# A change to a kernel

A Trainium2 kernel in raw Bass. Each change is traced through the code before it is run; then its result is given, and at the end why.

## The inputs

From the reference program:

~~~python
D_MODEL = 1024
BATCH = 1
SEQ = 512
DEPTH = 2
DEC_BATCH = 8
DEC_SEQ = 8
PAST_LEN = 2048
PAGE_SIZE = 128
D_MIX = D_MODEL
RET_HEADS = 4
RET_DK = D_MIX // 2 // RET_HEADS
RET_DV = RET_DK
RET_WIDTH = RET_HEADS * RET_DV
RET_CHUNK = 128
MLA_HEADS = 4
MLA_NOPE = 128
MLA_ROPE = 64
MLA_DV = (D_MIX - RET_WIDTH) // MLA_HEADS
MLA_WIDTH = MLA_HEADS * MLA_DV
Q_RANK = 384
KV_RANK = 256
MLA_SCALE = (MLA_NOPE + MLA_ROPE) ** -0.5
ATTN_BLOCK = 128
ROPE_BASE = 10000.0
EPS = 1e-6
GN_EPS = 1e-5
NEG_INF = -1e30
IN_COLS = 2 * RET_HEADS * RET_DK + 2 * RET_WIDTH + Q_RANK + KV_RANK + MLA_ROPE + MLA_WIDTH
kernel_name = "hymba_retention_mla_decode_step"
_drawn_inputs = setup_inputs
def setup_inputs(seed: int = 0) -> dict:
    key = jax.random.key(seed)
    ks = jax.random.split(key, 24)
    f32 = jnp.float32
    n_pages = PAST_LEN // PAGE_SIZE
    n_used = DEC_BATCH * n_pages
    n_pool = n_used + n_used // 4
    def nrm(k, shape, scale):
        return jax.random.normal(k, shape, f32) * scale
    def gain(k, n):
        return 1.0 + 0.02 * jax.random.normal(k, (DEPTH, n), f32)
    page_table = jax.random.permutation(ks[0], n_pool)[:n_used].reshape(DEC_BATCH, n_pages).astype(jnp.int32)
    return {
        "x_prompt": nrm(ks[1], (BATCH, SEQ, D_MODEL), 1.0),
        "x_sample": nrm(ks[2], (DEC_BATCH, DEC_SEQ, D_MODEL), 1.0),
        "cache_ckv": nrm(ks[3], (DEPTH, n_pool, PAGE_SIZE, KV_RANK), 1.0),
        "cache_kpe": nrm(ks[4], (DEPTH, n_pool, PAGE_SIZE, MLA_ROPE), 1.0),
        "state_ret": nrm(ks[5], (DEPTH, DEC_BATCH, RET_HEADS, RET_DK, RET_DV), 0.5),
        "page_table": page_table,
        "norm_w": gain(ks[6], D_MODEL),
        "w_in": nrm(ks[7], (DEPTH, D_MODEL, IN_COLS), D_MODEL ** -0.5),
        "q_a_norm_w": gain(ks[8], Q_RANK),
        "w_qb": nrm(ks[9], (DEPTH, Q_RANK, MLA_HEADS * (MLA_NOPE + MLA_ROPE)), Q_RANK ** -0.5),
        "qn_w": gain(ks[10], MLA_NOPE),
        "qp_w": gain(ks[11], MLA_ROPE),
        "kv_a_norm_w": gain(ks[12], KV_RANK),
        "kp_w": gain(ks[13], MLA_ROPE),
        "w_kb": nrm(ks[14], (DEPTH, KV_RANK, MLA_HEADS * MLA_NOPE), KV_RANK ** -0.5),
        "kn_w": gain(ks[15], MLA_NOPE),
        "w_vb": nrm(ks[16], (DEPTH, KV_RANK, MLA_HEADS * MLA_DV), KV_RANK ** -0.5),
        "ret_gn_w": gain(ks[17], RET_WIDTH),
        "w_out": nrm(ks[18], (DEPTH, D_MIX, D_MODEL), D_MIX ** -0.5),
    }
def setup_inputs(seed=0):
    import zlib
    import numpy as np
    out = dict(_drawn_inputs(seed))
    spreads = {}
    factors = {'cache_ckv': 2.788,
     'cache_kpe': 5.388,
     'q_a_norm_w': 8.0,
     'qn_w': 8.0,
     'qp_w': 8.0,
     'kv_a_norm_w': 2.865,
     'kp_w': 2.754,
     'kn_w': 8.0,
     'ret_gn_w': 4.887}
    for name, (base, spread) in spreads.items():
        noise = np.random.default_rng([zlib.crc32(name.encode()), seed]).standard_normal(out[name].shape)
        drawn = base * np.exp(spread * noise) if base else spread * noise
        out[name] = __import__('jax').numpy.asarray(drawn.astype(out[name].dtype))
    for name, factor in factors.items():
        out[name] = (out[name] * factor).astype(out[name].dtype)
    return out
~~~

## The kernel

This version passes the check below. Parts that the changes do not touch are left out, as marked.

~~~python
import numpy as np
import concourse.bass as bass
from concourse import mybir
from concourse.alu_op_type import AluOpType as ALU
FP32 = mybir.dt.float32
FP32R = mybir.dt.float32r
INT32 = mybir.dt.int32
ACT = mybir.ActivationFunctionType
AX = mybir.AxisListType
P = 128
DEPTH, D, SEQ = 2, 1024, 512
NB, NT = 8, 8
PAGE, NPAGE, POOL = 128, 16, 160
H, DK = 4, 128
ROPE, QR, KVR = 64, 384, 256
# ... lines 16 to 20 left out
KC = KVR // P
QC = QR // P
HW = H * DK
# ... lines 24 to 34 left out
PAIRS = NPAGE // 2
HALF = NPAGE // 2
QUARTERS = 4
QPAGES = NPAGE // QUARTERS
KT = NPAGE + 1
HQ = H * NT
# ... lines 41 to 44 left out
def constants():
# ... lines 46 to 72 left out
    parts = [("ident", np.eye(P)), ("neg_half", np.full((P, 1), -0.5)), ("fold", fold), ("pick", pick), ("ones", np.ones((P, P))), ("causal", causal), ("future", future),
# ... lines 74 to 76 left out
    at, place_of, cols = 0, {}, []
# ... lines 78 to 84 left out
def build(nc, x_prompt, x_sample, cache_ckv, cache_kpe, state_ret, page_table, norm_w, w_in, q_a_norm_w,
# ... lines 86 to 100 left out
    ident, ones, neg_half = const_view("ident"), const_view("ones"), const_view("neg_half")
# ... lines 102 to 133 left out
    KP_AT = S0_AT - 4 * NPAGE * ROPE
    HT_AT = END - 2 * 4 * DC * SEQ
    at = [HT_AT]
    hT_lo = place("hT_lo", [P, DC, SEQ], FP32R, at)
    hT_hi = place("hT_hi", [P, DC, SEQ], FP32R, at)
    at = [A0]
# ... lines 140 to 144 left out
    for par in range(2):
        w_hi.append(place(f"w_hi{par}", [P, DC, GW], FP32R, at))
        w_lo.append(place(f"w_lo{par}", [P, DC, GW], FP32R, at))
# ... lines 148 to 151 left out
    at = [NORM_AT]
# ... lines 153 to 159 left out
    at = [A0]
# ... lines 161 to 202 left out
    S = place("S", [P, H, DK], FP32, at)
# ... lines 204 to 221 left out
    at = [QT_AT]
# ... lines 223 to 225 left out
    at = [D0]
    assert NPAGE * KVR <= H * NB * DK
    ckv = [nc.alloc_sbuf_tensor_at("ckv0", [P, NPAGE, KVR], FP32, offset=S0_AT),
           place("ckv1", [P, NPAGE, KVR], FP32, at)]
    kp = [nc.alloc_sbuf_tensor_at("kp0", [P, NPAGE, ROPE], FP32, offset=KP_AT),
# ... lines 231 to 240 left out
    at = [W1_AT]
    cT_hi = place("cT_hi", [P, 2, 2 * KC, P], FP32R, at)
    cT_lo = place("cT_lo", [P, 2, 2 * KC, P], FP32R, at)
    ksq = place("ksq", [P, 2, 2, HQ + HW], FP32, at)
    nope = place("nope", [P, 2, NPAGE, HQ], FP32, at)
    rot = place("rot", [P, 2, NPAGE, HQ], FP32, at)
    kpT = place("kpT", [P, 2, P], FP32, at)
    assert at[0] <= W_END, (at[0], W_END)
    at = [W_END]
# ... lines 250 to 253 left out
    ps = nc.alloc_psum_tensor("ps", [P, 8, 512], FP32)
    layer_sems = []
    def sem(name, per_layer=True):
        s = nc.alloc_semaphore(name)
        if per_layer:
            layer_sems.append(s)
        return s
    NBLK = H * S_TILE
    TURN_AFTER = (-1, 1, 4, 8, 11)
    BANK = (1, 2, 3, 4, 6)
    X_BANKS = (0, 5, 7)
    Y_BANKS = (0, 5)
    OUT_ORDER = [(0, 0), (0, 1), (0, 2), (0, 3), (1, 0), (0, S_TILE), (1, 1), (1, 2), (1, 3), (1, S_TILE)] \
        + [(2, t) for t in range(TILES)]
    NTH = {gt: i + 1 for i, gt in enumerate(OUT_ORDER)}
    N_OUT = len(OUT_ORDER)
    LAST_TILES = (0, 1, 2, S_TILE, 3)
    def nth(g, t, L):
# ... lines 272 to 277 stand in the diff
    N_PAIR = NB * PAIRS
    W_PAR = (None, 1, 0)
    W0_AT_PAIR = (0, 2, 3)
    def mix_tile(k):
        return S_TILE if k == 0 else k - 1
    engines = ("tensor", "scalar", "vector", "gpsimd")
    fresh = sem("layer_counts_cleared", False)
    ident_in, const_in, pages_in = sem("identity_in", False), sem("const_in", False), sem("pages_in", False)
    x_in = [sem(f"x_in{t}", False) for t in range(TILES)]
    norm_in, norm_turned, norm_ok = sem("norm_w_in", False), sem("norm_w_turned", False), sem("norm_w_ready", False)
    wsmall_in, xold_in, s0_in, wout0_in, wout1_in = (sem(n) for n in
        ("wsmall_in", "xold_in", "s0_in", "wout0_in", "wout1_in"))
    raw_in = [sem(f"raw_in{k}") for k in range(4)]
    page_in = [sem(f"page_in{k}") for k in range(2 * QUARTERS)]
    out_done, state_out, x_out = sem("out_done"), sem("state_out"), sem("x_out", False)
    cleared = sem("cleared", False)
# ... lines 294 to 320 left out
    sc_ps, sc_max, p_ok, pT_ps, pT_kept, po_ps, po_ok = (sem(n) for n in
        ("attn_scores_in_psum", "attn_max_ready", "attn_probs_ready", "attn_probs_turned",
         "attn_probs_kept", "attn_out_in_psum", "attn_y_ready"))
    c_turned, c_hi_ok, c_lo_ok, kp_turned, kpT_ok, kk_ps, kk_sq, kk_kept, kk_ss, kk_rs = (sem(n) for n in
        ("page_latents_turned", "page_hi_kept", "page_lo_kept", "page_kpe_turned", "page_kpe_kept",
         "page_keys_in_psum", "page_keys_squared", "page_scores_kept", "page_keys_summed", "page_inv_root"))
    qs_ok, rp_ps, rp_kept, ds_ok, m1_ok, m1_turned, m2_ok, mb_ps, sh_ok, pr_ok = (sem(n) for n in
        ("sequence_queries_beside_w", "rotary_scores_in_psum", "rotary_scores_kept", "half_scores_ready",
         "max_over_tiles", "max_turned", "max_diagonal", "max_spread", "scores_shifted", "probs_ready"))
    den_ok, den_ps, pv_ps, pv_all, on_ok, ot_ps, pv_ok = (sem(n) for n in
        ("denominators_summed", "denominators_turned", "latents_attended_a_quarter", "latents_attended", "latents_divided",
         "attended_turned", "attended_kept"))
    dy_ps = sem("decode_v_in_psum")
    z_s_moved, out_s_moved = sem("z_sample_lo_moved"), sem("out_sample_lo_moved")
    y_ready, y_turned, y_hi, y_lo, out_ps, x_new = (sem(n) for n in
        ("y_ready", "y_turned", "y_hi_kept", "y_lo_kept", "out_in_psum", "x_new_ready"))
    running_sems = [out_done, state_out, wsmall_in, xold_in, wout0_in, wout1_in, w_hi_ok, w_lo_ok,
                    c_turned, c_hi_ok, c_lo_ok, kp_turned, kpT_ok, kk_ps, kk_sq, kk_kept, kk_ss, kk_rs,
                    qs_ok, rp_ps, rp_kept, ds_ok, m1_ok, m1_turned, m2_ok, mb_ps, sh_ok, pr_ok,
                    den_ok, den_ps, pv_ps, pv_all, on_ok, ot_ps, pv_ok, dy_ps,
                    y_ready, y_turned, y_hi, y_lo, out_ps, x_new, out_s_moved] + raw_in + page_in
    OUTS = 8
    X_OUTS = 6
# ... lines 344 to 349 stand in the diff
    def _(sp):
        yp_t = y_prompt[0].rearrange("(t p) d -> p t d", p=P)
        ys_t = y_sample.rearrange("b t d -> (b t) d")
        w_in_t = w_in.rearrange("l (c p) n -> l p c n", p=P)
        w_out_t = w_out.rearrange("l (c p) n -> l p c n", p=P)
        def spread(dst, src, l, n, done):
            row = src[l:l + 1, :] if isinstance(l, int) else src[bass.ds(l, 1), :]
            sp.dma_start(dst, row.to_broadcast((P, n))).then_inc(done, 16)
        def load_w_in(l):
            for k in range(4):
                sp.dma_start(raw[:, k, :, :], w_in_t[l][:, 2 * k:2 * k + 2, 0:GW]).then_inc(raw_in[k], 16)
        def load_small(l):
            spread(gn_b[:, :], ret_gn_w, l, HW, wsmall_in)
            spread(qa_b[:, :], q_a_norm_w, l, QR, wsmall_in)
            spread(kva_b[:, :], kv_a_norm_w, l, KVR, wsmall_in)
            spread(qp_b[:, :], qp_w, l, ROPE, wsmall_in)
# ... lines 366 to 381 left out
        for L in range(DEPTH):
# ... lines 383 to 410 left out
            def load_page(seq, b, n):
                v = sp.value_load(pages[0:1, seq * NPAGE + n:seq * NPAGE + n + 1] if isinstance(seq, int)
                                  else pages[0:1, bass.ds(seq * NPAGE + n, 1)], min_val=0, max_val=POOL - 1)
# ... lines 414 to 416 left out
            def load_seq(seq, b, wait, quarters=range(QUARTERS)):
                for k in quarters:
                    numbers = [load_page(seq, b, k * QPAGES + n) for n in range(QPAGES)]
                    if wait is not None:
                        sp.wait_ge(pv_ps, (wait + L * NB) * QUARTERS + (k + 1))
                    for n, v in enumerate(numbers):
                        sp.dma_start(kp[b][:, k * QPAGES + n, :], kpe_rows[bass.ds(v, 1), :, :]
                                     .rearrange("l p k -> (l p) k")).then_inc(page_in[QUARTERS * b + k], 16)
                        sp.dma_start(ckv[b][:, k * QPAGES + n, :], ckv_rows[bass.ds(v, 1), :, :]
                                     .rearrange("l p k -> (l p) k")).then_inc(page_in[QUARTERS * b + k], 16)
# ... lines 427 to 435 left out
            sp.wait_ge(po_ok, NBLK)
# ... lines 437 to 464 left out
            def store(g):
                cols = slice(OG[g], OG[g + 1])
# ... lines 467 to 487 left out
    def _(pe):
        def product(out, lhs, rhs, first, last):
            (a_hi, a_lo), (b_hi, b_lo) = lhs, rhs
            pe.matmul(out, a_hi, b_hi, start=first, stop=False)
            pe.matmul(out, a_hi, b_lo, start=False, stop=False)
            return pe.matmul(out, a_lo, b_hi, start=False, stop=last)
        def tile_products(out, t, w_h, w_l, chunks=range(DC), w0=None):
            for c in chunks:
# ... lines 496 to 500 left out
                else:
                    rows_t = slice(t * P, (t + 1) * P)
# ... lines 503 to 511 left out
        for L in range(DEPTH):
            def x_turn(t, l=L):
# ... lines 514 to 516 left out
                elif l == 0:
# ... lines 518 to 521 left out
                for half in range(2):
                    u = 2 * t + half
                    if u >= 3:
                        pe.wait_ge(x_lo, u - 2)
                    for c in range(4):
                        m = pe.transpose(ps[:, X_BANKS[u % 3], c * P:c * P + n], zc(t, c0 + (4 * half + c) * P, P),
                                         ident[0:n, 0:n])
# ... lines 529 to 543 left out
            if L == 0:
                x_turn(0)
                pe.wait_ge(norm_in, 16)
                pe.transpose(ps[:, 6, 0:DEPTH * DC], norm8[:, :], ident[0:DEPTH * DC, 0:DEPTH * DC])\
# ... lines 548 to 557 left out
            def latents(t):
# ... lines 559 to 564 left out
                for c in range(KC):
                    pe.transpose(ps[:, 0, c * P:c * P + n], zc(t, C_C + c * P, P), ident[0:n, 0:n])
                pe.transpose(ps[0:ROPE, 0, KC * P:KC * P + n], kpe[0:n, t, :], ident[0:n, 0:n])
                for c in range(QC):
                    m = pe.transpose(ps[:, 1, c * P:c * P + n], zc(t, C_QL + c * P, P), ident[0:n, 0:n])
# ... lines 570 to 581 left out
            def q_project(t):
# ... lines 583 to 587 left out
                for half in range(2):
                    for c in range(QC):
                        cols = slice(half * w, (half + 1) * w)
                        m = product(ps[0:n, half, 0:w], (ql_hi[:, t % 2, c, 0:n], ql_lo(t)[:, c, 0:n]),
# ... lines 592 to 604 left out
            def k_turn(t):
                pe.wait_ge(k_ok, t + 1)
                for h in range(H):
                    m = pe.transpose(ps[:, 2, h * P:(h + 1) * P], kn[:, h, :], ident)
                m.then_inc(k_turned, 1)
            def q_turn(t):
# ... lines 611 to 614 left out
                for h in range(H):
                    m = pe.transpose(ps[:, 5, h * P:h * P + n], qn[0:n, h, :], ident[0:n, 0:n])
                m.then_inc(q_turned, 1)
            def qp_turn(t):
# ... lines 619 to 624 left out
                for h in range(H):
                    m = pe.transpose(ps[0:ROPE, 2, h * P:h * P + n], qp[0:n, 1, h, :], ident[0:n, 0:n])
                m.then_inc(qp_turned, 1)
            def turn_wkb():
                pe.wait_ge(z_kept, (NG - 1) * TILES + S_TILE)
                for h in range(H):
                    for c in range(KC):
                        n = h * KC + c
                        m = pe.transpose(ps[:, 3 + n // 4, (n % 4) * P:(n % 4 + 1) * P],
                                         wkb[:, c, h * DK:(h + 1) * DK], ident)
# ... lines 635 to 655 left out
            def ret_turn(k):
# ... lines 657 to 666 left out
                for j in range(2 * H):
                    m = pe.transpose(ps[:, 6 + j // H, (j % H) * P:(j % H) * P + n], zc(t, j * DK, DK),
                                     ident[0:n, 0:n])
# ... lines 670 to 677 left out
            def step_read():
                pe.wait_ge(s0_in, 16 * H)
                pe.wait_ge(a_ok, 1)
                for half in range(2):
                    for h in range(H):
                        for g in range(GROUPS):
                            m = pe.matmul(ps[g * HQ:(g + 1) * HQ, 6 + half, h * DK:(h + 1) * DK],
                                          qkT[:, h, half * HQ:(half + 1) * HQ], S0[:, h, half * GROUPS + g, :],
                                          start=True, stop=True)
                m.then_inc(qs_ps, 1)
            def step_update(h):
# ... lines 689 to 692 left out
                for half in range(2):
                    toks = slice(half * HQ, (half + 1) * HQ)
                    m = pe.matmul(ps[:, 6 + half, :], z[toks, S_TILE, HW + h * DK:HW + (h + 1) * DK],
                                  vm[toks, :, :].rearrange("p b e -> p (b e)"), start=True, stop=True)
                m.then_inc(up_ps, 1)
            def ret_out(k):
# ... lines 699 to 705 left out
                if k == 0:
                    for half in range(2):
                        pe.matmul(ps[half * HQ:(half + 1) * HQ, 7, :], pick, read[:, half, :], start=True, stop=False)
# ... lines 709 to 720 left out
            def scores(n):
# ... lines 722 to 729 left out
                if n >= 2:
                    pe.wait_ge(po_ok, n - 1)
                keys = (i + 1) * P
                pe.matmul(ps[:, 3 + n % 2, 0:keys], qnT[:, i % 2, h, :], knT[:, h, 0:keys], start=True, stop=False)
                pe.matmul(ps[:, 3 + n % 2, 0:keys], qpT[:, i % 2, h, :], kpeT[:, 0:keys],
                          start=False, stop=True).then_inc(sc_ps, 1)
            def turn_probs(n):
# ... lines 737 to 743 left out
                for j in range(i + 1):
                    m = pe.transpose(ps[:, 5, j * P:(j + 1) * P], pr[:, n % 2, j * P:(j + 1) * P], ident)
# ... lines 746 to 755 left out
            S1 = L * NB
            def first_pages():
                pe.wait_ge(page_in[0], (1 + L * (NB // 2)) * (2 * QPAGES * 16))
                pe.wait_ge(s_ok, S_TILE)
                for j in range(2):
                    for c in range(KC):
                        m = pe.transpose(ps[:, 6, (2 * j + c) * P:(2 * j + c + 1) * P],
                                         ckv[0][:, j, c * P:(c + 1) * P], ident)
                m.then_inc(c_turned, 1)
            def first_rotary_keys():
                pe.wait_ge(r_norm, TILES)
                pe.transpose(ps[:, 7, 0:P], kp[0][:, 0:2, :].rearrange("p n k -> p (n k)"), ident)\
                    .then_inc(kp_turned, 1)
# ... lines 769 to 858 left out
            ret_turn(S_TILE)
            scores(13)
            ret_scores(S_TILE)
            turn_probs(12)
            ret_out(S_TILE)
            turn_probs(13)
            attend(12)
            attend(13)
            scores(14)
            scores(15)
            new_scores()
            turn_probs(14)
            first_pages()
            turn_probs(15)
            first_rotary_keys()
# ... lines 874 to 892 stand in the diff
                    pe.wait_ge(qs_ok, seq + 1)
                pe.wait_ge(c_lo_ok, n + 1)
                for j in tiles:
                    if not (first and q == 0):
                        pe.wait_ge(kk_kept, n * 2 + (j - 1))
                    elif j == 1:
                        pe.wait_ge(po_ok, NBLK)
                    for c in range(KC):
                        a = (cT_hi[:, par, 2 * j + c, :], cT_lo[:, par, 2 * j + c, :])
                        for k, (x, w) in enumerate(((a[0], wq_hi), (a[0], wq_lo), (a[1], wq_hi))):
                            for side in range(2):
                                w0 = b * HQ + side * CUT
                                m = pe.matmul(ps[:, 1 + 2 * j + side, 0:CUT], x, w[:, c, w0:w0 + CUT],
                                              start=c == 0 and k == 0, stop=c == KC - 1 and k == 2)
# ... lines 907 to 916 stand in the diff
            def tail_max_turn(s):
                pe.wait_ge(m1_ok, s + 1)
                pe.transpose(ps[:, 7, O_MT:O_MT + P], m1[:, :], ident).then_inc(m1_turned, 1)
            def tail_max_spread(s):
                pe.wait_ge(m2_ok, s + 1)
                pe.matmul(ps[:, 7, O_MB:O_MB + HQ], ones, mdiag[:, :], start=True, stop=True)\
                    .then_inc(mb_ps, 1)
            def tail_attend(s, b):
                pe.wait_ge(pr_ok, s + 1)
                for n in range(NPAGE):
                    g = n % GROUPS
                    m = pe.matmul(ps[g * HQ:(g + 1) * HQ, 7, O_PV:O_PV + KVR], Pr[:, b, n, :], ckv[b][:, n, :],
                                  start=n < GROUPS, stop=False)
                    if n % QPAGES == QPAGES - 1:
                        m.then_inc(pv_ps, 1)
                w = KVR // GROUPS
                for g in range(GROUPS):
                    cols = slice(g * w, (g + 1) * w)
                    pe.matmul(ps[g * HQ:(g + 1) * HQ, 7, O_PV + g * w:O_PV + (g + 1) * w], Pr[:, b, NPAGE, :],
                              c_new[:, cols], start=False, stop=True)
            def tail_den(s):
                pe.wait_ge(den_ok, s + 1)
                pe.matmul(ps[:, 7, O_DEN:O_DEN + 1], den[:, :, :].rearrange("p g c -> p (g c)"), ones[:, 0:1],
                          start=True, stop=True)\
                    .then_inc(den_ps, 1)
            def tail_turn(s):
                pe.wait_ge(on_ok, s + 1)
                for c in range(KC):
                    o = P + HQ + KVR + 16 + c * HQ
                    m = pe.matmul(ps[:, 7, o:o + HQ], on_s[:, c * P:(c + 1) * P], fold, start=True, stop=True)
                m.then_inc(ot_ps, 1)
# ... lines 948 to 964 stand in the diff
                        if q == 4:
                            tail_attend(seq - 1, 1 - b)
                        if q == 5:
                            tail_den(seq - 1)
                        if q == 6:
                            tail_turn(seq - 1)
            def y_turn(t):
                n = rows(t)
                if t == S_TILE:
                    pe.wait_ge(y_ready, L + 1)
# ... lines 975 to 983 stand in the diff
                    for c in range(4):
                        m = pe.transpose(ps[:, Y_BANKS[half], c * P:c * P + n], zc(t, c0 + c * P, P), ident[0:n, 0:n])
                    m.then_inc(y_turned, 1)
            def out_chunks(g, t, chunks):
                n_cols = OG[g + 1] - OG[g]
                if g == 0:
                    w_h, w_l = w0_hi, w0_lo
                else:
                    w_h, w_l = w_hi[W_PAR[g]], w_lo[W_PAR[g]]
                return tile_products(ps[:, BANK[t], 0:n_cols], t, lambda c: w_h[:, c, 0:n_cols],
                                     lambda c: w_l[:, c, 0:n_cols], chunks)
            def out_begin(g, t):
                if g == 0:
                    if t == 0:
                        pe.wait_ge(w_lo_ok, N_W * L + 4 * (NG + 1))
                    pe.wait_ge(y_lo, N_Y * L + 2 * (t + 1))
# ... lines 1000 to 1008 stand in the diff
                    pe.wait_ge(x_new, N_OUT * L + NTH[g - 1, t])
                out_chunks(g, t, range(DC // 2))
            def out_end(g, t):
                out_chunks(g, t, range(DC // 2, DC)).then_inc(out_ps, 1)
            def out_product(g, t):
                out_begin(g, t)
                out_end(g, t)
            def decoded_values():
                pe.wait_ge(pv_ok, NB * (L + 1))
                pe.wait_ge(wvb_again, 16 * (L + 1))
                for h in range(H):
                    for c in range(KC):
                        m = pe.matmul(ps[0:ST, 7, h * DK:(h + 1) * DK], olat[:, c, h, :],
                                      wvb[:, c, h * DK:(h + 1) * DK], start=c == 0, stop=c == KC - 1)
                m.then_inc(dy_ps, 1)
            sequence(S1, 0, 1, 1, True, False)
            with pe.Fori(1, NB // 2) as i:
                sequence(i * 2 + (S1 - 1), 1, i, i + 1, False, False)
                sequence(i * 2 + S1, 0, i + 1, i + 1, False, False)
            last = S1 + NB - 1
            sequence(last, 1, NB // 2, None, False, True)
# ... lines 1030 to 1033 left out
            tail_max_turn(last)
            out_end(0, 1)
            tail_max_spread(last)
            y_turn(3)
            out_begin(0, 2)
            tail_attend(last, 1)
            out_end(0, 2)
            tail_den(last)
            out_begin(0, 3)
            tail_turn(last)
# ... lines 1044 to 1061 left out
    def _(act):
        def keep_hi(t, banks, turned, n0, kept, scale, halves=range(2)):
            n = rows(t)
            for half in halves:
                u = 2 * t + half
                act.wait_ge(turned, n0 + u + 1)
                cs = slice(4 * half, 4 * half + 4)
                act.activation(hT_s[:, cs, 0:ST] if t == S_TILE else hT_hi[:, cs, t * P:t * P + n],
                               ps[:, banks[u % len(banks)], :].rearrange("p (c n) -> p c n", c=4)[:, :, 0:n],
                               ACT.Copy, scale=scale).then_inc(kept, 1)
        act.wait_ge(cleared, 1)
        act.activation(stat[:, 47:48], stat[:, 47:48], ACT.Copy)
        for L in range(DEPTH):
# ... lines 1075 to 1084 left out
            def split(g, chunks=range(4)):
                for k in chunks:
# ... lines 1087 to 1091 left out
                    for j in range(2):
                        c = 2 * k + j
                        m = act.activation(w_hi[(g + L) % 2][:, c, :], raw[:, k, j, :], ACT.Copy,
                                           scale=normT[:, L * DC + c:L * DC + c + 1])
                    m.then_inc(w_hi_ok, 1)
            def move_z(g):
                act.wait_ge(z_in_psum, TILES * g + TILES)
                act.activation(z[0:ST, S_TILE, g * GW:(g + 1) * GW], ps[ST:P, BANK[S_TILE], 0:GW], ACT.Copy)\
                    .then_inc(z_s_moved, 1)
            if L == 0:
                keep_x_hi(0, (0,))
                act.wait_ge(norm_turned, 1)
                act.activation(normT[:, :], ps[:, 6, 0:DEPTH * DC], ACT.Copy).then_inc(norm_ok, 1)
# ... lines 1105 to 1132 left out
            def split_keys():
                act.wait_ge(wsmall_in, 16 * SMALL * (L + 1))
                act.activation(wq_hi[:, :, HQ:HQ + HW], wkb[:, :, :], ACT.Copy).then_inc(wkb_hi_ok, 1)
# ... lines 1136 to 1140 left out
            def split_projections():
                act.wait_ge(w_lo_ok, N_W * L + 4 * NG)
                act.activation(wvb_hi[:, :, :], wvb[:, :, :], ACT.Copy).then_inc(pw_hi, 1)
                act.wait_ge(gr_ok, TILES)
                for c in range(QC):
                    act.activation(wqb_hi[c][:, :], wqb[:, c, :], ACT.Copy).then_inc(pw_hi, 1)
# ... lines 1147 to 1163 left out
            def keep_wkbT():
                act.wait_ge(wkbT_ps, 1)
                act.activation(wkbT[:, :, :].rearrange("p h (c k) -> p (h c k)", c=KC),
                               ps[:, 3:5, :].rearrange("p b n -> p (b n)"), ACT.Copy).then_inc(wkbT_kept, 1)
# ... lines 1168 to 1174 left out
            def keep_latents(t):
# ... lines 1176 to 1180 left out
                act.activation(ql_hi[:, t % 2, :, 0:n],
                               ps[:, 1, 0:QC * P].rearrange("p (c n) -> p c n", c=QC)[:, :, 0:n],
                               ACT.Copy).then_inc(lat_kept, 1)
                act.activation(cl_hi[:, t % 2, :, 0:n],
                               ps[:, 0, 0:KC * P].rearrange("p (c n) -> p c n", c=KC)[:, :, 0:n],
                               ACT.Copy).then_inc(lat_kept, 1)
                act.activation(kpeT[0:ROPE, t * P:t * P + n], ps[0:ROPE, 0, KC * P:KC * P + n], ACT.Copy)\
                    .then_inc(lat_kept, 1)
            def keep_v(t):
                act.wait_ge(v_ps, t + 1)
                act.activation(V[:, t, :], ps[:, 2, :], ACT.Copy).then_inc(v_kept, 1)
# ... lines 1192 to 1205 left out
            def keep_k(t):
                act.wait_ge(k_turned, t + 1)
                act.activation(knT[:, :, t * P:(t + 1) * P],
                               ps[:, 2, :].rearrange("p (h n) -> p h n", h=H), ACT.Copy).then_inc(k_kept, 1)
            def keep_q(t):
# ... lines 1211 to 1214 left out
                act.activation(qnT[:, t % 2, :, 0:n],
                               ps[:, 5, :].rearrange("p (h n) -> p h n", h=H)[:, :, 0:n],
                               ACT.Copy, scale=qkn_w[:, 0:1]).then_inc(q_kept, 1)
            def keep_qp(t):
# ... lines 1219 to 1221 left out
                if t == S_TILE:
                    act.wait_ge(pads_ok, 1)
                    for half in range(2):
                        m = act.activation(qp_s[half * ROPE:(half + 1) * ROPE, :, half, :, :].rearrange("p b h q -> p h b q"),
                                           src.rearrange("p h (b q) -> p h b q", b=NB), ACT.Copy)
                    m.then_inc(qp_kept, 1)
                else:
                    if t >= 2:
                        act.wait_ge(sc_ps, H * (t - 1))
                    act.activation(qpT[0:ROPE, t % 2, :, 0:n], src, ACT.Copy).then_inc(qp_kept, 1)
            def keep_absorbed():
                act.wait_ge(absorb_ps, 1)
                for c in range(KC):
                    act.activation(qt32[:, c, :, :, :].rearrange("p b h q -> p h b q"),
                                   ps[:, 2, c * H * ST:(c + 1) * H * ST].rearrange("p (h b q) -> p h b q", h=H, b=NB),
                                   ACT.Copy).then_inc(absorb_kept, 1)
                act.drain()
                act.activation(qt_hi[:, :, :, :, :].rearrange("p c b h q -> p (c b h q)"),
                               qt32[:, :, :, :, :].rearrange("p c b h q -> p (c b h q)"), ACT.Copy)\
                    .then_inc(absorb_kept, 1)
            def ret_keep(k):
# ... lines 1243 to 1246 left out
                act.activation(qkT[:, :, 0:n], ps[:, 6:8, :].rearrange("p b (h n) -> p (b h) n", h=H)[:, :, 0:n],
                               ACT.Copy).then_inc(r_kept, 1)
            def keep_read():
                act.wait_ge(qs_ps, 1)
                act.activation(read[:, :, :], ps[:, 6:8, :], ACT.Copy).then_inc(qs_kept, 1)
            def step_scale(h):
                act.wait_ge(up_ok, h + 1)
                act.activation(S0[:, h, :, :], S0[:, h, :, :], ACT.Copy, scale=float(np.exp(NT * np.float64(LOG_G[h]))))\
# ... lines 1255 to 1264 left out
            def keep_probs(n):
# ... lines 1266 to 1269 left out
                act.activation(prT[:, n % 2, 0:(i + 1) * P], ps[:, 5, 0:(i + 1) * P], ACT.Copy).then_inc(pT_kept, 1)
            S1 = L * NB
            def first_pages_hi():
                act.wait_ge(c_turned, S1 * PAIRS + 1)
                act.activation(cT_hi[:, 0, :, :].rearrange("p a n -> p (a n)"), ps[:, 6, :], ACT.Copy)\
                    .then_inc(c_hi_ok, 1)
            def keep_first_rotary_keys():
                act.wait_ge(kp_turned, S1 * PAIRS + 1)
                act.activation(kpT[:, 0, :], ps[:, 7, 0:P], ACT.Copy).then_inc(kpT_ok, 1)
# ... lines 1279 to 1348 left out
            keep_probs(11)
            keep_qp(S_TILE)
            keep_q(S_TILE)
            ret_keep(S_TILE)
            probs(12)
            keep_absorbed()
            keep_probs(12)
            probs(13)
            keep_probs(13)
            probs(14)
            probs(15)
            keep_probs(14)
            first_pages_hi()
            keep_probs(15)
            keep_first_rotary_keys()
            def keep_pair(n, q, first):
# ... lines 1365 to 1375 stand in the diff
                    act.wait_ge(kk_ss, n - 1)
                for j in range(2):
                    act.wait_ge(kk_ps, n * 2 + (j + 1))
                    act.activation(ksq[:, q % 2, j, :].rearrange("p (s c) -> p s c", s=2),
                                   ps[:, 1 + 2 * j:3 + 2 * j, 0:CUT], ACT.Square).then_inc(kk_sq, 1)
# ... lines 1381 to 1387 stand in the diff
                act.activation(Pr[:, b, :, :], Ssc[:, b, :, :], ACT.Exp).then_inc(pr_ok, 1)
            def split_out(g, chunks=range(4)):
                n = OG[g + 1] - OG[g]
                for k in chunks:
                    if k == 0 and g == 0:
                        act.wait_ge(wout0_in, 16 * 4 * (L + 1))
                    if k == 0 and g == 1:
                        act.wait_ge(wout1_in, 16 * 4 * (L + 1))
                        act.wait_ge(ds_ok, 2 * NB * (L + 1))
                    if g == 2:
                        if k == 0:
                            act.wait_ge(dy_ps, L + 1)
                        act.wait_ge(raw_in[k], 16 * (N_RAW * L + NG + 1))
                    src = (wout0[:, k, :, :], wout1[:, k, :, :], raw[:, k, :, 0:n])[g]
                    dst = w0_hi if g == 0 else w_hi[W_PAR[g]]
                    act.activation(dst[:, 2 * k:2 * k + 2, 0:n], src, ACT.Copy).then_inc(w_hi_ok, 1)
            def move_out(g, L):
# ... lines 1405 to 1408 left out
                act.activation(out_s[:, 0:n_cols], ps[ST:P, BANK[S_TILE], 0:n_cols], ACT.Copy).then_inc(out_s_moved, 1)
            def keep_y_hi(t):
                keep_hi(t, Y_BANKS, y_turned, N_Y * L, y_hi, 0.5)
            def sequence(seq, b, first, last):
                for q in range(PAIRS):
                    n = seq * PAIRS + q
                    if q + 1 < PAIRS or not last:
                        keep_pair(n + 1, (q + 1) % PAIRS, first and q == 0)
                    if q == 0 and not first:
                        act.wait_ge(ds_ok, seq * 2 - 1)
                    if last and q + 1 == PAIRS:
                        keep_y_hi(0)
                    square_pair(n, seq, b, q, first and q < 2)
                    if q == 3 and not first:
                        tail_exp(seq - 1, 1 - b)
                    if first and q == 7:
                        split_out(0, (0,))
                    if last and q in W0_AT_PAIR:
                        split_out(0, (W0_AT_PAIR.index(q) + 1,))
            sequence(S1, 0, True, False)
            with act.Fori(1, NB // 2) as i:
                sequence(i * 2 + (S1 - 1), 1, False, False)
                sequence(i * 2 + S1, 0, False, False)
            last = S1 + NB - 1
            sequence(last, 1, False, True)
# ... lines 1434 to 1436 left out
            tail_exp(last, 1)
# ... lines 1438 to 1445 left out
    def _(dve):
        def keep_lo(t, banks, turned, hi, n0, kept, scale, halves=range(2)):
            n = rows(t)
            for half in halves:
                u = 2 * t + half
                dve.wait_ge(turned, n0 + u + 1)
                dve.wait_ge(hi, n0 + u + 1)
                cs = slice(4 * half, 4 * half + 4)
# ... lines 1454 to 1463 left out
        for L in range(DEPTH):
# ... lines 1465 to 1579 left out
            half = ROPE // 2
            def latents(t):
# ... lines 1582 to 1588 left out
                for k, name in enumerate(("cos_a", "sin_a")):
                    tab = const_view(name)[0:n, t * half:(t + 1) * half].rearrange("p (o k) -> p o k", o=1)
                    dve.tensor_tensor(kpe_t[0:n, k, t, :].rearrange("p (a k) -> p a k", a=2), kz,
                                      tab.to_broadcast((n, 2, half)), ALU.mult)
                dve.drain()
                dve.tensor_tensor(kpe[0:n, t, 0:half], kpe_t[0:n, 0, t, 0:half], kpe_t[0:n, 1, t, half:ROPE], ALU.subtract)
                dve.tensor_tensor(kpe[0:n, t, half:ROPE], kpe_t[0:n, 0, t, half:ROPE], kpe_t[0:n, 1, t, 0:half], ALU.add)
# ... lines 1596 to 1726 left out
            def attn_out(n):
# ... lines 1728 to 1732 left out
                dve.scalar_tensor_tensor(out=y, in0=ps[:, 3 + n % 2, 0:DK], scalar=mx[:, n, 3:4], in1=y,
                                         op0=ALU.mult, op1=ALU.mult).then_inc(po_ok, 1)
            S1 = L * NB
            def beside_w(seq, b):
                c0 = b * (HQ + HW)
                for dst, src in ((wq_hi, qt_hi), (wq_lo, qt_lo)):
                    m = dve.tensor_copy(dst[:, :, c0:c0 + HQ],
                                        src[:, :, bass.ds(seq - S1, 1), :, :].rearrange("p c b h q -> p c (b h q)")
                                        .bitcast(FP32))
                m.then_inc(qs_ok, 1)
            def first_queries():
                dve.drain()
                beside_w(S1, 0)
            def first_pages_lo():
                dve.wait_ge(c_hi_ok, S1 * PAIRS + 1)
                dve.tensor_tensor(cT_lo[:, 0, :, :].rearrange("p a n -> p (a n)"), ps[:, 6, :],
                                  cT_hi[:, 0, :, :].rearrange("p a n -> p (a n)").bitcast(FP32),
                                  ALU.subtract).then_inc(c_lo_ok, 1)
# ... lines 1751 to 1838 left out
            attn_out(12)
            first_queries()
            attn_out(13)
            ret_state(S_TILE)
            attn_max(14)
            attn_max(15)
            ret_norm(S_TILE)
            new_scores_out()
            first_pages_lo()
            attn_out(14)
            attn_out(15)
            for b in range(2):
                dve.memset(Ssc[ST:P, b, NPAGE, :], NEG)
            dve.memset(m1[:, HQ:P], 0.0)
            dve.memset(mdiag[:, :], 0.0)
            dve.drain()
# ... lines 1855 to 1862 stand in the diff
                hs, k = divmod(q, PAIRS // 2)
                c0 = HQ * (1 - b)
                dve.tensor_reduce(kss[:, hs, 2 * k:2 * k + 2, :],
                                  ksq[:, q % 2, :, c0:c0 + HW].rearrange("p j (h k) -> p j h k", h=H),
                                  AX.X, ALU.add).then_inc(kk_ss, 1)
            def half_scores(s, b, hs):
                dve.wait_ge(rp_kept, s * PAIRS + (hs + 1) * (PAIRS // 2))
                dve.wait_ge(kk_rs, s * PAIRS + (hs + 1) * (PAIRS // 2))
                half = slice(hs * HALF, (hs + 1) * HALF)
                dve.tensor_tensor(Tn[:, :, :].rearrange("p n (h q) -> p n h q", h=H),
                                  nope[:, b, half, :].rearrange("p n (h q) -> p n h q", h=H),
                                  krs[:, hs, :, :].rearrange("p n (h o) -> p n h o", o=1).to_broadcast((P, HALF, H, NT)),
                                  ALU.mult)
                dve.drain()
                dve.tensor_tensor(Ssc[:, b, half, :], rot[:, b, half, :], Tn[:, :, :], ALU.add).then_inc(ds_ok, 1)
                dve.drain()
            def tail_max(s, b):
                src = s_new[0:ST, bass.ds(s - S1, 1), :, :].rearrange("p b h q -> p (b h q)")
# ... lines 1881 to 1884 left out
            def tail_diag(s):
# ... lines 1886 to 1888 left out
                dve.tensor_scalar(mdiag[0:HQ, :], ident[0:HQ, 0:HQ], m2[:, 0:1], None, ALU.mult).then_inc(m2_ok, 1)
# ... lines 1890 to 1906 left out
            def tail_keep(s):
                dve.wait_ge(ot_ps, s + 1)
                for c in range(KC):
                    o = P + HQ + KVR + 16 + c * HQ
                    m = dve.tensor_copy(olat[:, c, :, bass.ds((s - S1) * NT, NT)],
# ... lines 1912 to 1937 left out
            def sequence(seq, b, first, last):
                for q in range(PAIRS):
                    n = seq * PAIRS + q
                    if q + 1 < PAIRS or not last:
                        keep_pair(n + 1, (q + 1) % PAIRS, False)
                    if not first:
                        if q == 2:
                            tail_diag(seq - 1)
                        if q == 3:
                            tail_shift(seq - 1, 1 - b)
                        if q == 6:
                            tail_divide(seq - 1)
                        if q == 7:
                            tail_keep(seq - 1)
                    if q == 1 and not first:
                        half_scores(seq - 1, 1 - b, 1)
                        tail_max(seq - 1, 1 - b)
                    if first and q == 7:
                        split_out(0, (0,))
                    if last and q in W0_AT_PAIR:
                        split_out(0, (W0_AT_PAIR.index(q) + 1,))
                    if last and q + 1 == PAIRS:
                        keep_y_lo(0)
                    sum_pair(n, b, q)
                    if q == 4:
                        half_scores(seq, b, 0)
                        if not first:
                            tail_den(seq - 1, 1 - b)
                    if q == 5 and not last:
                        beside_w(seq + 1, 1 - b)
            sequence(S1, 0, True, False)
            with dve.Fori(1, NB // 2) as i:
                sequence(i * 2 + (S1 - 1), 1, False, False)
                sequence(i * 2 + S1, 0, False, False)
            last = S1 + NB - 1
            sequence(last, 1, False, True)
            keep_y_lo(1)
            half_scores(last, 1, 1)
            tail_max(last, 1)
            keep_y_lo(2)
            tail_diag(last)
            tail_shift(last, 1)
            keep_y_lo(3)
            tail_den(last, 1)
# ... lines 1982 to 1985 left out
            tail_divide(last)
            x_add(0, 2, L)
            tail_keep(last)
# ... lines 1989 to 2003 left out
    def _(pool):
# ... lines 2005 to 2016 left out
        for L in range(DEPTH):
# ... lines 2018 to 2046 left out
            for t in range(TILES):
                pool.wait_ge(lat_sq, 3 * (t + 1))
                for k, w in enumerate((QR, KVR, ROPE)):
                    c = slice(8 * k + t, 8 * k + t + 1)
# ... lines 2051 to 2062 left out
            def rope_q(t):
                n = rows(t)
                half = ROPE // 2
# ... lines 2066 to 2069 left out
                for k, name in enumerate(("cos_a", "sin_a")):
                    tab = const_view(name)[0:n, t * half:(t + 1) * half].rearrange("p (o k) -> p o k", o=1)
                    pool.tensor_tensor(qp[0:n, 1 + k, :, :].rearrange("p h (a k) -> p (h a) k", a=2), q0,
                                       tab.to_broadcast((n, 2 * H, half)), ALU.mult)
                pool.drain()
                c, s = qp[0:n, 1, :, :], qp[0:n, 2, :, :]
                pool.tensor_tensor(c[:, :, 0:half], c[:, :, 0:half], s[:, :, half:ROPE], ALU.subtract)
                pool.tensor_tensor(c[:, :, half:ROPE], c[:, :, half:ROPE], s[:, :, 0:half], ALU.add)\
# ... lines 2078 to 2143 left out
            S1 = L * NB
# ... lines 2145 to 2147 left out
            def pair_norms(n, s, q, first):
                hs, k = divmod(q, PAIRS // 2)
                c = slice(2 * k, 2 * k + 2)
# ... lines 2151 to 2156 left out
                if k == 0 and not first:
# ... lines 2158 to 2160 left out
            for s in range(2):
                for q in range(PAIRS):
                    pair_norms((S1 + s) * PAIRS + q, S1 + s, q, s == 0)
            with pool.Fori(1, NB // 2) as i:
                for k in range(2):
                    for q in range(PAIRS):
                        pair_norms((i * 2 + (S1 + k)) * PAIRS + q, i * 2 + (S1 + k), q, False)
# ... lines 2168 to 2186 left out
~~~

## The check

Each version is built for the chip and then run in the instruction-level simulator with its race detector on. The run must end, and the outputs must be finite and agree with the reference within bounds. A version can fail by a data race, a semaphore race, a deadlock, NaN or inf, wrong values, a read of memory that it has not written, or a refusal by the build. The simulator fills memory that was never written with NaN and refuses most reads of bytes that still belong to an earlier tile. The race detector takes semaphore waits and drains, with what follows from them, as order. Queue order serves between TensorE's matmuls and transposes, except in the row-tile case below; on another engine it does not order a compute instruction's write after an earlier compute instruction's read, whatever the distance. It also counts as data races, when nothing orders them, two engines on one PSUM bank and 32-partition quadrant, reads included; two matmuls from different row tiles of one tiling mode into one bank and quadrant; and two Pool instructions in which different Q7 cores both read or both write the same 16 partitions, the cores being counted from each operand's start partition. A wait on an engine's compute instruction covers its earlier compute instructions. Most reads of SBUF or PSUM bytes last written under another tensor's name are refused, padding included.

## Change 1, to the kernel above

~~~diff
--- before.py
+++ after.py
@@ -272,6 +272,10 @@
         if g == 2 and L + 1 == DEPTH:
             return N_OUT - TILES + 1 + LAST_TILES.index(t)
         return NTH[g, t]
+    C_BANKS = (5, 6)
+    KP_BANK = 0
+    ROT_BANK, ROT_COL = 4, (HQ + HW) // 2
+    HALF_P = P // 2
     N_W = 4 * (NG + 3)
     N_RAW = NG + 1
     N_Y = 2 * TILES
@@ -344,6 +348,12 @@
     SMALL = 10
     block_cm = nc.Block()
     block = block_cm.__enter__()
+    def by_half(c, par):
+        return c[:, par, :, :].rearrange("p a (s n) -> p s a n", s=2)
+    def turned_latents(pair):
+        w = 2 * KC * HALF_P
+        return ps[:, C_BANKS[0]:C_BANKS[1] + 1, pair * w:(pair + 1) * w]\
+            .rearrange("p s (a n) -> p s a n", n=HALF_P)
     def zc(t, c0, n):
         return z[0:rows(t), t, c0:c0 + n]
     @block.sync
@@ -874,19 +884,33 @@
             attend(14)
             attend(15)
             CUT = (HQ + HW) // 2
-            def turn_pair(n, b, q, use):
-                if q % (QPAGES // 2) == 0:
-                    pe.wait_ge(page_in[QUARTERS * b + q // (QPAGES // 2)],
-                               (use + L * (NB // 2)) * (2 * QPAGES * 16))
-                pe.wait_ge(c_lo_ok, n)
+            def turn_kpe(b, k, pair):
+                p0 = k * QPAGES + 2 * pair
+                return pe.transpose(ps[:, KP_BANK, pair * P:(pair + 1) * P],
+                                    kp[b][:, p0:p0 + 2, :].rearrange("p n k -> p (n k)"), ident)
+            def turn_latents(b, k, pair):
                 for j in range(2):
                     for c in range(KC):
-                        m = pe.transpose(ps[:, 0, (2 * j + c) * P:(2 * j + c + 1) * P],
-                                         ckv[b][:, 2 * q + j, c * P:(c + 1) * P], ident)
-                m.then_inc(c_turned, 1)
+                        at = ((pair * 2 + j) * KC + c) * HALF_P
+                        for half in range(2):
+                            keys = slice(half * HALF_P, (half + 1) * HALF_P)
+                            m = pe.transpose(ps[:, C_BANKS[half], at:at + HALF_P],
+                                             ckv[b][keys, k * QPAGES + 2 * pair + j, c * P:(c + 1) * P],
+                                             ident[keys, keys])
+                return m
+            def turn_second_pair():
+                pe.wait_ge(c_lo_ok, S1 * PAIRS + 1)
+                pe.wait_ge(kpT_ok, S1 * PAIRS + 1)
+                turn_kpe(0, 0, 1).then_inc(kp_turned, 1)
+                turn_latents(0, 0, 1).then_inc(c_turned, 1)
+            def turn_quarter(n, b, k, use):
+                pe.wait_ge(page_in[QUARTERS * b + k], (use + L * (NB // 2)) * (2 * QPAGES * 16))
+                pe.wait_ge(c_lo_ok, n)
                 pe.wait_ge(kpT_ok, n)
-                pe.transpose(ps[:, 5, 0:P], kp[b][:, 2 * q:2 * q + 2, :].rearrange("p n k -> p (n k)"), ident)\
-                    .then_inc(kp_turned, 1)
+                turn_kpe(b, k, 0)
+                turn_kpe(b, k, 1).then_inc(kp_turned, 2)
+                turn_latents(b, k, 0)
+                turn_latents(b, k, 1).then_inc(c_turned, 2)
             def pair_keys(n, seq, b, q, first, tiles):
                 par = q % 2
                 if q == 0:
@@ -907,10 +931,12 @@
                     m.then_inc(kk_ps, 1)
             def pair_rotary(n, seq, b, q, first):
                 par = q % 2
-                if not (first and q == 0):
+                if first and q == 0:
+                    pe.wait_ge(po_ok, NBLK)
+                else:
                     pe.wait_ge(rp_kept, n)
                 pe.wait_ge(kpT_ok, n + 1)
-                pe.matmul(ps[:, 6, 0:2 * HQ], kpT[:, par, :],
+                pe.matmul(ps[:, ROT_BANK, ROT_COL:ROT_COL + 2 * HQ], kpT[:, par, :],
                           qp_s[:, bass.ds(seq - S1, 1), :, :, :].rearrange("p b j h q -> p (b j h q)"),
                           start=True, stop=True).then_inc(rp_ps, 1)
             O_MT, O_MB, O_PV, O_DEN, O_T = 0, P, P + HQ, P + HQ + KVR, P + HQ + KVR + 1
@@ -948,17 +974,19 @@
             def sequence(seq, b, use, next_use, first, last):
                 for q in range(PAIRS):
                     n = seq * PAIRS + q
-                    if q + 1 < PAIRS:
-                        turn_pair(n + 1, b, q + 1, use)
-                    elif not last:
-                        turn_pair(n + 1, 1 - b, 0, next_use)
+                    if first and q == 0:
+                        turn_second_pair()
+                    if q % 2 and q + 1 < PAIRS:
+                        turn_quarter(n + 1, b, (q + 1) // 2, use)
+                    elif q % 2 and not last:
+                        turn_quarter(n + 1, 1 - b, 0, next_use)
                     if last and q + 1 == PAIRS:
                         y_turn(0)
                     pair_keys(n, seq, b, q, first, (0,))
                     if q == 2 and not first:
                         tail_max_turn(seq - 1)
+                    pair_rotary(n, seq, b, q, first)
                     pair_keys(n, seq, b, q, first, (1,))
-                    pair_rotary(n, seq, b, q, first)
                     if not first:
                         if q == 2:
                             tail_max_spread(seq - 1)
@@ -975,9 +1003,9 @@
                 for half in range(2):
                     u = 2 * t + half
                     if u == 0:
+                        pe.wait_ge(kpT_ok, N_PAIR * (L + 1))
+                    elif u == 1:
                         pe.wait_ge(c_lo_ok, N_PAIR * (L + 1))
-                    elif u == 1:
-                        pe.wait_ge(kpT_ok, N_PAIR * (L + 1))
                     else:
                         pe.wait_ge(y_lo, N_Y * L + u - 1)
                     c0 = C_GA if half else C_GR
@@ -1000,9 +1028,9 @@
                     if t < 2:
                         pe.wait_ge(kk_kept, 2 * N_PAIR * (L + 1) - 1)
                     elif t < S_TILE:
-                        pe.wait_ge(kk_kept, 2 * N_PAIR * (L + 1))
+                        pe.wait_ge(rp_kept, N_PAIR * (L + 1))
                     else:
-                        pe.wait_ge(rp_kept, N_PAIR * (L + 1))
+                        pe.wait_ge(c_lo_ok, N_PAIR * (L + 1))
                 else:
                     if t == 0:
                         pe.wait_ge(w_lo_ok, N_W * L + 4 * (NG + g + 1))
@@ -1365,11 +1393,10 @@
                 par = q % 2
                 act.wait_ge(c_turned, n + 1)
                 if not first:
-                    act.wait_ge(rp_ps, n - 1)
-                act.activation(cT_hi[:, par, :, :].rearrange("p a n -> p (a n)"), ps[:, 0, :], ACT.Copy)\
-                    .then_inc(c_hi_ok, 1)
+                    act.wait_ge(kk_ps, n * 2 - 2)
+                act.activation(by_half(cT_hi, par), turned_latents(par), ACT.Copy).then_inc(c_hi_ok, 1)
                 act.wait_ge(kp_turned, n + 1)
-                act.activation(kpT[:, par, :], ps[:, 5, 0:P], ACT.Copy).then_inc(kpT_ok, 1)
+                act.activation(kpT[:, par, :], ps[:, KP_BANK, par * P:(par + 1) * P], ACT.Copy).then_inc(kpT_ok, 1)
             def square_pair(n, seq, b, q, first):
                 CUT = (HQ + HW) // 2
                 if not first:
@@ -1381,7 +1408,7 @@
                     src = ps[:, 1 + 2 * j, 0:HQ] if b == 0 else ps[:, 2 + 2 * j, CUT - HQ:CUT]
                     act.activation(nope[:, b, 2 * q + j, :], src, ACT.Copy).then_inc(kk_kept, 1)
                 act.wait_ge(rp_ps, n + 1)
-                act.activation(rot[:, b, 2 * q:2 * q + 2, :].rearrange("p n c -> p (n c)"), ps[:, 6, 0:2 * HQ],
+                act.activation(rot[:, b, 2 * q:2 * q + 2, :].rearrange("p n c -> p (n c)"), ps[:, ROT_BANK, ROT_COL:ROT_COL + 2 * HQ],
                                ACT.Copy).then_inc(rp_kept, 1)
             def tail_exp(s, b):
                 act.wait_ge(sh_ok, s + 1)
@@ -1855,8 +1882,7 @@
             def keep_pair(n, q, first):
                 par = q % 2
                 dve.wait_ge(c_hi_ok, n + 1)
-                dve.tensor_tensor(cT_lo[:, par, :, :].rearrange("p a n -> p (a n)"), ps[:, 0, :],
-                                  cT_hi[:, par, :, :].rearrange("p a n -> p (a n)").bitcast(FP32),
+                dve.tensor_tensor(by_half(cT_lo, par), turned_latents(par), by_half(cT_hi, par).bitcast(FP32),
                                   ALU.subtract).then_inc(c_lo_ok, 1)
             def sum_pair(n, b, q):
                 dve.wait_ge(kk_sq, n * 2 + 2)
~~~

### Trace

1. The hunks in order.
- Constants: `C_BANKS = (5, 6)`, `KP_BANK = 0`, `ROT_BANK = 4`, `ROT_COL = (32 + 512) // 2 = 272`, `HALF_P = 64`.
- Views: `by_half` over `cT_hi`/`cT_lo`; `turned_latents(pair)` over banks 5 and 6, 256 columns per pair.
- PE: `turn_pair` becomes `turn_kpe` (bank 0), `turn_latents` (64-row transposes into banks 5 and 6), `turn_second_pair` and `turn_quarter`. The last increments `kp_turned` and `c_turned` by 2.
- PE `pair_rotary`: output moves to bank 4, columns 272:336; the first pair waits on `po_ok`.
- PE `sequence`: turns at odd `q` only; `pair_rotary` moves ahead of `pair_keys(..., (1,))`.
- `y_turn`: the waits on `kpT_ok` and `c_lo_ok` swap.
- `out_begin`: tiles 2 and 3 wait on `rp_kept`, the sample tile on `c_lo_ok`.
- ACT `keep_pair`: `rp_ps` wait replaced by `kk_ps >= 2n - 2`; new PSUM sources.
- ACT `rot` copy reads bank 4.
- DVE `keep_pair` reads `turned_latents(par)`.

2. Operands. Each latent transpose reads `ckv[b][keys, ...]` of shape [64, 128] with `ident[keys, keys]`, both starting at partition 0 or both at 64, and writes [128, 64]. The Trainium skill, "TensorE: Matmul & The Clock Gate", requires the tile's row position to match the operands' start partition, one of 0/32/64/96, which holds. `at = ((pair*2 + j)*2 + c)*64` runs 0..192 for pair 0 and 256..448 for pair 1, ending at 512. The read view is [p, s=bank, a=2j+c, n=64] and `by_half` puts key `s*64 + n` of chunk `a` in its place, so the values land as before. Row tile 0 writes bank 5 only and row tile 64 writes bank 6 only, so the two row tiles share no bank.

3. Semaphore counts, layer 0. `c_turned` goes to 1 in `first_pages`, 2 in `turn_second_pair`, then 4, 6, ... `turn_quarter` runs at q = 1, 3, 5, 7 in seven sequences and q = 1, 3, 5 in the last: 31 calls, 2 + 62 = 64 = `N_PAIR`. `kp_turned` counts the same. ACT's wait `c_turned >= 3` for pair 2 is met by one increment only, the step from 2 to 4. The Trainium skill, "Trainium Kernel Development and Optimization", lists increments of 1 for compute semaphores; whether the builder refuses 2 is not shown in the printed lines, and the verdict does not rest on it.

4. Can the waits all be met? `turn_quarter(2)` at q = 1 needs `c_lo_ok >= 2` and `kpT_ok >= 2`, given by `keep_pair(1)`, which needs only `turn_second_pair`. `turn_quarter(4)` at q = 3 needs `keep_pair(3)`; ACT there waits `c_turned >= 4` and `kk_ps >= 4`, both issued on PE at q = 1. At q = 7, `turn_quarter(8, 1, 0, 1)` needs `keep_pair(7)`, waiting on `kk_ps >= 12` from q = 5. No cycle appears.

5. PE writes against earlier readers. `turn_second_pair` writes banks 0, 5, 6 after `c_lo_ok >= 1` (`first_pages_lo`, the last reader of bank 6) and `kpT_ok >= 1`, which comes after `keep_probs(15)` on ACT and so covers bank 5. The last earlier users of bank 0 are in lines left out. `turn_quarter(n)` waits `c_lo_ok >= n` and `kpT_ok >= n`, so pair n-1 has been read by DVE and ACT. Bank 0 has ACT as its only reader in the loop. These writes are ordered.

6. Bank 4, now shared by keys (columns 0:272) and rotary scores (272:336). `pair_rotary(n)` waits `rp_kept >= n`, the `rot` copy of pair n-1, which is ACT's last read in `square_pair(n-1)` and covers the square and the `nope` copy. `pair_keys(n, (1,))` follows it on PE. ACT reads bank 4 only after `kk_ps >= 2n + 2`. The `start=True` of the key matmul clears written-bits and leaves data, so columns 272:336 survive until the copy. For n = 0, `pe.wait_ge(po_ok, NBLK)` covers `attn_out(15)` on bank 4. Closed by `rp_kept`.

7. Overwrites of `cT_hi[par]` and `kpT[par]`. ACT `keep_pair(n)` waits `kk_ps >= 2n - 2`, the j = 1 matmuls of pair n-2. `pair_rotary(n-2)` now precedes them, so that wait covers both readers. DVE's write of `cT_lo[par]` follows through `c_hi_ok >= n + 1`. The replaced wait is sufficient for these tensors.

8. Readers of banks 5 and 6 against each other. The removed `turn_pair(m)` held `pe.wait_ge(c_lo_ok, m)` for every pair, so ACT's read for pair m followed DVE's read for pair m-1 through `c_turned`. Now odd pairs arrive with the even pair before them. Is ACT `keep_pair(3)` ordered after DVE `keep_pair(2)`?
- DVE `keep_pair(2)` waits `c_hi_ok >= 3`, reads `turned_latents(0)` (banks 5 and 6, columns 0:256, all 128 partitions), and raises `c_lo_ok` to 3.
- ACT `keep_pair(3)` at q = 2 reads `turned_latents(1)` (same banks, columns 256:512). Its waits are `c_turned >= 4` and `kk_ps >= 4`.
- `c_turned` reaches 4 in `turn_quarter(2)`, behind `c_lo_ok >= 2` only.
- `kk_ps` reaches 4 in `pair_keys(1, (1,))`, behind `c_lo_ok >= 2` only.
- ACT's preceding `square_pair(1)` has `first and q < 2` true, so it skips `kk_ss`; it waits `kk_ps >= 3`, `kk_ps >= 4` and `rp_ps >= 2`, all from PE instructions issued before the first `c_lo_ok >= 3` wait, which stands in `pair_keys(2)`.
No chain runs from `c_lo_ok = 3` to ACT's read, and DVE does not wait for `c_hi_ok >= 4` before its own. The Trainium skill, "PSUM — Partial Sum Buffer", states that two engines on one bank and quadrant collide, ScalarE read against VectorE read included, even at disjoint columns. The check counts this as a data race.

9. Middle and last trips of the same pair of reads. For m = 5, ACT waits `c_turned >= 6`, `kk_ps >= 8`; `square_pair(3)` adds `kk_ss >= 2`, which is `sum_pair(1)`, issued on DVE after `keep_pair(2)` and well before `keep_pair(4)`. For m = 63, `kk_ss >= 60` is `sum_pair(59)`, ahead of DVE `keep_pair(62)`. Even m is ordered by `turn_quarter`'s `c_lo_ok >= m`, and m = 1 by `turn_second_pair`. Every odd m from 3 on lacks the order.

10. The tail. `y_turn` u = 0 writes bank 0 behind `kpT_ok >= 64`; u = 1 writes bank 5 behind `c_lo_ok >= 64`. `out_begin` uses `BANK = (1, 2, 3, 4, 6)`: banks 1 and 2 behind `kk_kept >= 127`, banks 3 and 4 behind `rp_kept >= 64`, bank 6 behind `c_lo_ok >= 64`. Each wait names the last reader of its bank.

11. Weighing. Operands, counts and values hold, and no deadlock was found. The increment by 2 is an open point with no printed line showing a refusal. The missing order of step 8 is a property of the waits themselves, so it exists on every schedule, first at pairs 2 and 3 of the first decoded sequence in layer 0. The forecast is a data race: ACT and DVE on PSUM banks 5 and 6 with nothing between them.

Verdict before the run: it fails with a data race (chance of passing: 5 in 100).

### Result

The version failed with a data race.

~~~text
PsumBankConflict: PSUM bank conflict (core 0): Activation READ(ps) and the earlier DVE READ(ps) both use PSUM bank 5, partitions 0-31, and nothing orders them: the earlier instruction is DVE instruction #406 and engine Activation is only synchronized with DVE instructions through #404.
Prior Instruction I-15308 : DVE TensorTensor wait:S[page_hi_kept]>=3 out=[dt.float32r@cT_lo_140_set:[[1024, 128], [64, 2], [128, 4], [1, 64]]] in=[dt.float32@ps_set+2560:[[4096, 128], [512, 2], [1, 256]], dt.float32@cT_hi_139_set:[[1024, 128], [64, 2], [128, 4], [1, 64]]] op=AluOpType.subtract  update:S[page_lo_kept]++1
Current Instruction I-12727 : ACT Activation wait:S[page_keys_in_psum]>=4 out=[dt.float32r@cT_hi_139_set+512:[[1024, 128], [64, 2], [128, 4], [1, 64]]] in=[dt.float32@ps_set+2816:[[4096, 128], [512, 2], [1, 256]], 0, 1, 0] func=ActivationFunctionType.Copy  update:S[page_hi_kept]++1
~~~

## Trying a fix

Step 8 found this: DVE instruction #406, waiting `page_hi_kept` >= 3, is `keep_pair(2)`; the Activation waiting `page_keys_in_psum` >= 4 is `keep_pair(3)`, covered only through #404. ACT must wait `c_lo_ok >= n`; placed in its `keep_pair`, that also mends step 9's odd pairs.

~~~diff
--- before.py
+++ after.py
@@ -1395,4 +1395,5 @@
                 if not first:
                     act.wait_ge(kk_ps, n * 2 - 2)
+                    act.wait_ge(c_lo_ok, n)
                 act.activation(by_half(cT_hi, par), turned_latents(par), ACT.Copy).then_inc(c_hi_ok, 1)
                 act.wait_ge(kp_turned, n + 1)
~~~

ACT now reads pair n only after DVE's subtraction for pair n-1, and `c_hi_ok` already orders DVE behind ACT within a pair. No cycle appears: that subtraction needs only ACT's earlier `keep_pair(n-1)`. The next increment of `c_lo_ok` follows this wait through `c_hi_ok`, so no semaphore race is expected. The remaining risk is a fault that the first hid, in bank 4 or at the tail, where the printed waits appear complete. Chance of passing: 87 in 100.

The patched version passed the check.

The patched version passed: the race is gone and nothing behind it showed; it was not run on a chip. The patch cures the fault with a real order. It gives up the overlap of ACT's copy of an odd pair with DVE's subtraction of the pair before. For even pairs the wait is redundant, since `turn_quarter` already waits `c_lo_ok >= n` before turning them. No other printed place needs the same mend. The "needs only" of the try leaves out DVE's queue: that subtraction also follows `sum_pair(n-3)`, which needs ACT's `square_pair(n-3)`, and that stands ahead of the new wait in ACT's queue.

## Why change 1 failed

The rule stands in the check and on the page that step 8 cites: two engines on one bank and quadrant need an order, reads and disjoint columns included. Before the change, `pe.wait_ge(c_lo_ok, n)` in `turn_pair` supplied it through `c_turned`, for every pair but a layer's first. A chip would be harmed whenever the reads overlap: the page reports a collision error and wrong data for colliding readers (not run for this kernel).

The trace in hindsight. Step 8 decided it, and the patched version bears it out. Step 9's last sentence is too wide. In every sequence but a layer's first, ACT runs `tail_exp` at q = 3, which waits `sh_ok`. DVE runs `tail_shift` at q = 3 after its `keep_pair` of the pair at index 4. If `tail_shift`, whose body is left out, raises `sh_ok`, as the names say, then ACT's read of the pair at index 5 (m = 13, 21, ..., 61 in layer 0) was already ordered. Pair 3 was not, so the verdict stands.

Step 1's "turns at odd `q` only" leaves out `turn_second_pair` at q = 0 of the first sequence, which steps 3 to 5 do count. Step 10's last sentence is loose for banks 1 and 3: `kk_kept >= 127` and `rp_kept >= 64` are raised by later ACT copies from banks 2 and 4, and so cover the last readers without naming them.

The doubt of steps 3 and 11 over `then_inc(..., 2)` is settled for the build and the simulator: the patched version keeps those increments; on a chip it is not run. Step 5 left the last earlier users of bank 0 to left-out lines, and the check raised nothing there in the patched version. Steps 8 and 9 took the reader list of banks 5 and 6 from printed lines only.

To carry over. When one producer step fills a PSUM bank for two consumer turns and a per-turn wait becomes a per-batch wait, list the orders that the dropped wait carried between the ScalarE and VectorE readers of that bank. Disjoint columns give no protection; in a shared quadrant the later read must be ordered after the earlier one, for example by a wait on the earlier reader's semaphore or on a later compute instruction of its engine, or through a chain of waits, as `c_turned` gave before the change.
